# A change to a kernel

A Trainium2 kernel in raw Bass. Each change is traced through the code before it is run; then its result is given, and at the end why.

## The inputs

From the reference program:

~~~python
D_MODEL = 1024
BATCH = 1
SEQ = 512
DEPTH = 2
CHUNK = 64
N_MIXERS = 3
ROPE_THETA = 10000.0
NORM_EPS = 1e-6
D_FF = 2816
FFN_RES = 0.5
A_HEADS = 16
A_KV_HEADS = 2
A_HEAD_DIM = 64
A_WINDOW = 128
A_WIN_CHUNKS = A_WINDOW // CHUNK
B_HEADS = 16
B_Q_LORA = 384
B_KV_LORA = 256
B_NOPE = 64
B_ROPE = 32
B_V = 64
Q_BLOCK = 128
C_HEADS = 16
C_HEAD_DIM = 64
C_PREV_CHUNKS = 8
C_REL_CLIP = 128
N_A = len(range(0, DEPTH, N_MIXERS))
N_B = len(range(1, DEPTH, N_MIXERS))
N_C = len(range(2, DEPTH, N_MIXERS))
kernel_name = "hybrid_chunk_causal_swa_mla_relbias_macaron"
_drawn_inputs = setup_inputs
def setup_inputs(seed: int = 0) -> dict:
    key = jax.random.key(seed)
    ks = iter(jax.random.split(key, 32))
    f32 = jnp.float32
    def dense(shape, fan_in):
        return jax.random.normal(next(ks), shape, f32) * (fan_in ** -0.5)
    def gain(shape):
        return jnp.ones(shape, f32) + 0.05 * jax.random.normal(next(ks), shape, f32)
    x = jax.random.normal(next(ks), (BATCH, SEQ, D_MODEL), f32)
    return {
        "x": x,
        "ffn1_norm": gain((DEPTH, D_MODEL)),
        "ffn1_w_gate_up": dense((DEPTH, D_MODEL, 2 * D_FF), D_MODEL),
        "ffn1_w_down": dense((DEPTH, D_FF, D_MODEL), D_FF),
        "mix_norm": gain((DEPTH, D_MODEL)),
        "ffn2_norm": gain((DEPTH, D_MODEL)),
        "ffn2_w_gate_up": dense((DEPTH, D_MODEL, 2 * D_FF), D_MODEL),
        "ffn2_w_down": dense((DEPTH, D_FF, D_MODEL), D_FF),
        "a_w_in": dense((N_A, D_MODEL, (A_HEADS + 2 * A_KV_HEADS) * A_HEAD_DIM), D_MODEL),
        "a_sinks": 0.5 * jax.random.normal(next(ks), (N_A, A_HEADS), f32),
        "a_w_out": dense((N_A, A_HEADS * A_HEAD_DIM, D_MODEL), A_HEADS * A_HEAD_DIM),
        "b_w_in": dense((N_B, D_MODEL, B_Q_LORA + B_KV_LORA + B_ROPE), D_MODEL),
        "b_q_norm": gain((N_B, B_Q_LORA)),
        "b_kv_norm": gain((N_B, B_KV_LORA)),
        "b_w_q_up": dense((N_B, B_Q_LORA, B_HEADS * (B_NOPE + B_ROPE)), B_Q_LORA),
        "b_w_kv_up": dense((N_B, B_KV_LORA, B_HEADS * (B_NOPE + B_V)), B_KV_LORA),
        "b_w_out": dense((N_B, B_HEADS * B_V, D_MODEL), B_HEADS * B_V),
        "c_w_in": dense((N_C, D_MODEL, 3 * C_HEADS * C_HEAD_DIM), D_MODEL),
        "c_rel_bias": 0.5 * jax.random.normal(next(ks), (N_C, 2 * C_REL_CLIP + 1, C_HEADS), f32),
        "c_w_out": dense((N_C, C_HEADS * C_HEAD_DIM, D_MODEL), C_HEADS * C_HEAD_DIM),
        "final_norm": gain((D_MODEL,)),
    }
def setup_inputs(seed=0):
    import zlib
    import numpy as np
    out = dict(_drawn_inputs(seed))
    spreads = {}
    factors = {'mix_norm': 3.292, 'a_sinks': 64.0, 'b_q_norm': 8.0, 'b_kv_norm': 6.095}
    for name, (base, spread) in spreads.items():
        noise = np.random.default_rng([zlib.crc32(name.encode()), seed]).standard_normal(out[name].shape)
        drawn = base * np.exp(spread * noise) if base else spread * noise
        out[name] = __import__('jax').numpy.asarray(drawn.astype(out[name].dtype))
    for name, factor in factors.items():
        out[name] = (out[name] * factor).astype(out[name].dtype)
    return out
~~~

## The kernel

This version passes the check below. Parts that the changes do not touch are left out, as marked.

~~~python
from contextlib import ExitStack
import numpy as np
import concourse.bass as bass
from concourse import mybir
F32 = mybir.dt.float32
F32R = mybir.dt.float32r
ALU = mybir.AluOpType
ACT = mybir.ActivationFunctionType
AX = mybir.AxisListType
P = 128
D = 1024
S = 512
F = 2816
KD = D // P
TT = S // P
LAYERS = 2
# ... lines 17 to 19 left out
HD = 64
HEADS = 16
PAIRS = HEADS // 2
ROPE_B = 32
QD = HD + ROPE_B
KQ, KKV = 384 // P, 256 // P
KV_HEADS = 4
KV_COLS = KV_HEADS * 2 * HD
KV_BLOCKS = HEADS // KV_HEADS
# ... lines 29 to 31 left out
GROUPS = [(0, 8), (8, 8), (16, F // P - 16)]
SLOTS = 4
AHEAD = 3
FIRST = TT * 2
C_ID, C_CA = 0, P
C_SA, C_TB, C_END = C_CA + S, C_CA + 2 * S, C_CA + 3 * S
G_FFN1, G_MIX, G_FFN2, G_FIN = 0, LAYERS * KD, 2 * LAYERS * KD, 3 * LAYERS * KD
G_Q, G_KV, G_ROWS = G_FIN + KD, G_FIN + KD + KQ, G_FIN + KD + KQ + KKV
def weight_blocks():
    out = []
    ffn = []
# ... lines 43 to 55 stand in the diff
NORMS = 3 * LAYERS + 1 + 2
def block_a(n0, c):
    return n0 + (c if c < 1 else c + 1)
def angles(dim):
    inv = np.float32(1.0) / np.float32(10000.0) ** (np.arange(0, dim, 2, dtype=np.float32) / np.float32(dim))
    return inv.astype(np.float32)[:, None] * np.arange(S, dtype=np.float32)[None, :]
def constants():
# ... lines 63 to 69 left out
    c[HD:QD, C_TB:C_TB + S] = np.tile(np.cos(b), (2, 1))
# ... lines 71 to 73 left out
FFN_BLOCKS = 2 * F // P + len(GROUPS) * KD
def rings():
    def four(count):
        return [((3, 4, 0, 1)[i % 4], 4) for i in range(count)]
    def two(count):
        return [((0, 1)[i % 2], 2) for i in range(count)]
# ... lines 80 to 86 stand in the diff
def kv_raw(w, slot):
    return w[:, slot, :, :].rearrange("p k m -> p (k m)")
def kv_interleaved(w, slot):
    return kv_raw(w, slot).rearrange("p (r t f) -> p r t f", t=2, f=HD)
def kv_parted(w, slot):
    return kv_raw(w, slot).rearrange("p (t r f) -> p r t f", t=2, f=HD)
def kv_weights(w, slot, part, c):
    at = (part * KKV + c) * KV_HEADS * HD
# ... lines 95 to 97 left out
def build(nc, x, gains, weights, a_sinks, consts, out):
    (ffn1_gu, ffn1_d, ffn2_gu, ffn2_d, a_in, a_out, b_in, b_qup, b_kvup, b_out) = weights
    with ExitStack() as ctx:
        def sb(name, shape, dt=F32):
            return ctx.enter_context(nc.sbuf_tensor(name, shape, dt))
        def sem(name):
            return ctx.enter_context(nc.semaphore(name))
        xT = sb("xT", [P, KD, S])
        with ExitStack() as shared:
            v_b = shared.enter_context(nc.sbuf_tensor("v_b", [P, TT, HEADS * HD], F32))
            pt_2 = shared.enter_context(nc.sbuf_tensor("pt_2", [P, 2, TT, S], F32))
            kt_b = [shared.enter_context(nc.sbuf_tensor(f"kt_{e}", [P, PAIRS, S], F32)) for e in range(2)]
# ... lines 110 to 113 left out
        lat_hi = sb("lat_hi", [P, KQ + KKV, S], F32R)
        lat_lo = sb("lat_lo", [P, KQ + KKV, S], F32R)
# ... lines 116 to 118 left out
        xg = sb("xg", [P, 2, S])
        acc = sb("acc", [P, S])
        sq = sb("sq", [P, 2, S])
        r_x = sb("r_x", [P, S])
        m_q = sb("m_q", [P, S])
        r_kv = sb("r_kv", [P, S])
        diag = sb("diag", [P, TT, P])
        cst = sb("cst", [P, C_END])
        ones = sb("ones", [P, P])
# ... lines 128 to 133 stand in the diff
        def view(at, *shape):
            size = int(np.prod(shape))
            v = work[:, at:at + size]
            return v.rearrange("p (a b) -> p a b", a=shape[0]) if len(shape) == 2 else v
        gs, sg, sgr, hid = (view(2 * S * i, 2, S) for i in range(4))
        x_tok, xgf = view(0, TT, D), view(0, KD, S)
# ... lines 140 to 147 left out
        lt = view(10 * P, 2, S)
        qt_b, k_pe = view(20 * P, 2, S), view(20 * P + 2 * S, S)
# ... lines 150 to 176 left out
        evac_done = sem("evac_done")
        misc_full = sem("misc_full")
        misc_free = sem("misc_free")
# ... lines 180 to 185 left out
        h_ready = sem("h_ready")
        acc_done = sem("acc_done")
        pow_done = sem("pow_done")
        nstep = sem("nstep")
# ... lines 190 to 197 left out
        rot_done = sem("rot_done")
# ... lines 199 to 212 left out
        bmask = sem("bmask")
        bmax = sem("bmax")
        kv_full = sem("kv_full")
# ... lines 216 to 221 stand in the diff
        fin_v = sem("fin_v")
        fin_s = sem("fin_s")
        block = ctx.enter_context(nc.Block())
        def repeat(eng, count, body, first=False, last=False):
# ... lines 226 to 240 left out
        def _(sp):
            sp.dma_start(cst[:, 0:P], consts[:, 0:P]).then_inc(c_in, 16)
            def load_x(q):
                c = slice(q * D // 4, (q + 1) * D // 4)
                sp.dma_start(x_tok[:, :, c], x[0].rearrange("(t p) d -> p t d", p=P)[:, :, c]).then_inc(x_in[q], 16)
            for q in range(3):
                load_x(q)
            def slot_free(n, d=0):
                sp.wait_ge(split_done, n + 4 * d + 1)
            def load(n, d, src):
                slot_free(n, d)
                k, m = BLOCKS[n]
                dst = kv_raw(w_raw, n % SLOTS).rearrange("p (k m) -> p k m", k=KKV) if m == KV_COLS else w_raw[:, n % SLOTS, 0:k, 0:m]
                sp.dma_start(dst, src).then_inc(raw_in[n % SLOTS], 16)
            def cols(w, col, m):
                return w.rearrange("(k p) c -> p k c", p=P)[:, :, bass.ds(col, m)]
            def ffn(n, w_gu, w_d):
# ... lines 258 to 268 left out
            def square(n, w):
                def step(s, d):
                    for j in range(4):
                        load(n + 4 * s + j, d, cols(w, (4 * s + j) * P + d * (4 * P), P))
                repeat(sp, KD // 4, step)
                return n + KD
# ... lines 275 to 279 left out
            def swap(c):
                sp.wait_ge(evac_done, block_a(k_block, c) + FIRST + 1)
                if c >= 2:
                    sp.wait_ge(sine_done, c - 1)
                for x in range(4):
                    y = x ^ 1
                    sp.dma_start(swapped[c % 2][x * ROPE_B:(x + 1) * ROPE_B, :],
                                 raw_a[y * ROPE_B:(y + 1) * ROPE_B, c % 2, :]).then_inc(swap_in[c % 2], 16)
            for j in range(2, 2 + PAIRS + KD):
                if j < 2 + PAIRS:
                    load(k_block + j, 0, cols(a_in[0], (j - 2) * P, P))
                else:
                    load(k_block + j, 0, cols(a_out[0], (j - 2 - PAIRS) * P, P))
                if j == 6:
                    swap(0)
                elif 8 <= j < 8 + PAIRS:
                    swap(j - 7)
# ... lines 297 to 315 stand in the diff
            assert n == len(BLOCKS)
            for i in range(TT):
                for half in range(2):
                    if half == 0:
                        sp.wait_ge(fin_v, i + 1)
                    else:
                        sp.wait_ge(fin_s, i + 1)
                    sp.dma_start(out[0, i * P:(i + 1) * P, half * S:(half + 1) * S],
                                 o_stage[:, (2 * i + half) * S:(2 * i + half + 1) * S]).then_inc(y_out, 16)
            sp.wait_ge(y_out, 16 * 2 * TT)
        @block.gpsimd
        def _(pool):
# ... lines 328 to 334 left out
            def power(m):
                pool.wait_ge(misc_free, m + 1)
                g.tensor_tensor(st[:, 1, :], st[:, 0, :], mhalf[:, :], ALU.pow).then_inc(pow_done, 1)
            def ffn(n, m):
                for _, tiles in GROUPS:
                    t = count["tiles"]
                    def body(s, d, t=t):
                        for j in range(2):
                            pool.wait_ge(silu_done, t + 2 * s + j + 1 + 2 * d)
                            g.tensor_tensor(sgr[:, j, :], sg[:, j, :], r_x[:, :], ALU.mult).then_inc(sgr_done, 1)
# ... lines 345 to 349 left out
            def rotate(c, n, raw, cos, t2, dst):
                pool.wait_ge(evac_done, n + FIRST + 1)
                g.tensor_tensor(dst, raw, cos, ALU.mult).then_inc(t1_done, 1)
                pool.wait_ge(t1_done, c + 1)
                pool.wait_ge(sine_done, c + 1)
                g.tensor_tensor(dst, dst, t2, ALU.add).then_inc(rot_done, 1)
# ... lines 356 to 362 left out
            n += 2 + PAIRS
            power(M_A)
            n += KD
# ... lines 366 to 382 stand in the diff
        @block.scalar
        def _(act):
            a = nc.scalar
            act.dma_start(xg[0:G_ROWS, 0, 0:P], gains).then_inc(c_in, 16)
            act.dma_start(sink[:, :], a_sinks.partition_broadcast(P)).then_inc(t_in, 16)
            def high(n, d=0):
                if n >= len(BLOCKS):
                    return
                k, m = BLOCKS[n]
                act.wait_ge(raw_in[n % SLOTS], loaded(n) + 16 * d)
                if n >= SLOTS:
                    act.wait_ge(pe_done, n + 4 * d + FIRST - SLOTS + 1)
                sl = n % SLOTS
                if m == KV_COLS:
                    last = a.activation(kv_parted(w_hi, sl), kv_interleaved(w_raw, sl), ACT.Copy)
                else:
                    last = a.activation(w_hi[:, sl, 0:k, 0:m], w_raw[:, sl, 0:k, 0:m], ACT.Copy)
                if m == QD:
                    last = a.activation(behind(w_hi, sl, k), exchanged(w_raw, sl, k), ACT.Copy)
                last.then_inc(hi_done, 1)
            count = {"sq": 0, "add": ADDS_START, "tiles": 0}
            def squared(src, first):
# ... lines 405 to 407 left out
                c = count["add"]
                act.wait_ge(acc_done, c - 1)
                a.activation(sq[:, (c + 1) % 2, :], src, ACT.Square).then_inc(sq_done, 1)
                count["add"] += 1
            def gained_high(dst, src, gain, block, first):
# ... lines 413 to 421 stand in the diff
            def ffn(n, gain):
                for gi, (_, tiles) in enumerate(GROUPS):
                    t = count["tiles"]
                    def up(s, d, n=n, t=t):
                        for j in range(2):
                            blk, tile = n + 4 * s + 2 * j, t + 2 * s + j
                            high(blk + AHEAD, d)
                            act.wait_ge(evac_done, blk + 4 * d + FIRST + 1)
                            a.activation(sg[:, j, :], gs[:, j, :], ACT.Silu).then_inc(silu_done, 1)
                            high(blk + 1 + AHEAD, d)
                            act.wait_ge(evac_done, blk + 4 * d + FIRST + 2)
                            a.activation(y_hi[:, bass.ds(2 * s + j + 2 * d, 1), :], hid[:, j:j + 1, :],
                                         ACT.Copy).then_inc(hid_hi, 1)
# ... lines 435 to 438 left out
            def head_pair_out(p):
                act.wait_ge(o_full, p + 1)
                a.activation(y_hi[:, bass.ds(p % PAIRS, 1), :] if isinstance(p, int) else
                             y_hi[:, bass.ds(p - PAIRS, 1), :],
                             OB[:, :].rearrange("p (a s) -> p a s", a=1), ACT.Copy).then_inc(o_hi, 1)
            act.wait_ge(g_done, 1)
            for k in range(KD):
                act.wait_ge(pe_done, k + 1)
                a.activation(h_hi[:, k, :], bank[k % 2][:, :], ACT.Copy, scale=gT[:, G_FFN1 + k:G_FFN1 + k + 1])
                a.activation(xT[:, k, :], bank[k % 2][:, :], ACT.Copy).then_inc(evac_done, 1)
# ... lines 449 to 451 left out
            for k in range(SQ_START, KD):
                act.wait_ge(evac_done, k + 1)
# ... lines 454 to 462 left out
            for p in range(PAIRS + 1):
                if p > 0:
                    for e in range(2):
                        act.wait_ge(t_full, 2 * (p - 1) + e + 1)
                        a.activation(pt_a[:, e, :], SC[e][:, :], ACT.Copy).then_inc(pt_done, 1)
                if p + 1 < PAIRS:
                    high(n + 3 + p + AHEAD)
                if p < PAIRS:
                    for e in range(2):
                        act.wait_ge(mx_ready, 2 * p + e + 1)
                        for i in range(TT):
                            a.activation(p_a[e][:, i * P:(i + 1) * P], SC[e][:, i * P:(i + 1) * P], ACT.Exp,
                                         bias=sm[:, e, 1, i:i + 1], scale=SCALE_A,
                                         accum_out=sm[:, e, 3, i:i + 1])
                        a.activation(sm[:, e, 2, :], sm[:, e, 1, :], ACT.Exp,
                                     bias=sink[:, 2 * p + e:2 * p + e + 1]).then_inc(exp_done, 1)
                if p > 0:
                    head_pair_out(p - 1)
# ... lines 481 to 492 stand in the diff
                    if half == 0:
                        act.wait_ge(kv_full, 3 * g + 3)
                    else:
                        act.wait_ge(pe_done, n + g + FIRST + 1)
                    for i in range(2):
# ... lines 498 to 504 stand in the diff
                for b, tiles in enumerate(S_BANKS):
                    act.wait_ge(t_full, T_B + 3 * h + b + 1)
                    for i in tiles:
                        last = a.activation(
                            pt_b[h % 3][:, 0:i + 1, i * P:(i + 1) * P],
                            TB[b][:, S_AT[i]:S_AT[i] + (i + 1) * P].rearrange("p (j q) -> p j q", j=i + 1),
                            ACT.Copy)
                    last.then_inc(pt_done, 1)
            def exponentials(h):
                for b, tiles in enumerate(S_BANKS):
                    act.wait_ge(mx_ready, 2 * PAIRS + 3 * h + b + 1)
                    for i in tiles:
                        last = a.activation(p_b[h % 2][:, P_AT[i]:P_AT[i] + (i + 1) * P],
                                            SC[b][:, S_AT[i]:S_AT[i] + (i + 1) * P], ACT.Exp,
                                            bias=sm[:, 0, 1, i:i + 1], scale=SCALE_B,
                                            accum_out=sm[:, 0, 2, i:i + 1])
                    last.then_inc(exp_done, 1)
            high(n + AHEAD)
            for h in range(HEADS):
# ... lines 524 to 537 stand in the diff
                squared(xT[:, k, :], k == 0)
            act.wait_ge(evac_done, n - 1 + FIRST + 1)
            a.activation(xg[:, 0, :], xT[:, KD - 1, :], ACT.Square).then_inc(act_sq, 1)
            act.wait_ge(nstep, 4 * NORMS)
            for i in range(TT):
                act.wait_ge(fin_full, TT + i + 1)
                a.activation(o_stage[:, (2 * i + 1) * S:(2 * i + 2) * S], FIN[TT + i][:, :], ACT.Copy,
                             scale=st[:, 5, i:i + 1]).then_inc(fin_s, 1)
        @block.vector
        def _(dve):
            v = nc.vector
            count = {"h": 0, "sq": 0, "add": 0, "stat": 0, "n": 0, "tiles": 0, "sstep": 0}
            def low(n, d=0):
                if n >= len(BLOCKS):
                    return
                k, m = BLOCKS[n]
                dve.wait_ge(hi_done, n + 4 * d + 1)
                sl = n % SLOTS
                if m == KV_COLS:
                    last = v.tensor_tensor(kv_parted(w_lo, sl), kv_interleaved(w_raw, sl),
                                           kv_parted(w_hi, sl).bitcast(F32), ALU.subtract)
                else:
                    last = v.tensor_tensor(w_lo[:, sl, 0:k, 0:m], w_raw[:, sl, 0:k, 0:m],
                                           w_hi[:, sl, 0:k, 0:m].bitcast(F32), ALU.subtract)
                if m == QD:
                    last = v.tensor_tensor(behind(w_lo, sl, k), exchanged(w_raw, sl, k),
                                           behind(w_hi, sl, k).bitcast(F32), ALU.subtract)
                last.then_inc(split_done, 1)
            def product(n, d=0):
                dve.wait_ge(pe_done, n + 4 * d + FIRST + 1)
                return bank[RING[n][0]]
            def added(first):
# ... lines 570 to 575 left out
                v.tensor_tensor(acc[:, :], acc[:, :], sq[:, (c + 1) % 2, :], ALU.add).then_inc(acc_done, 1)
                count["add"] += 1
            def gained_low(hi, lo, src, gain, first):
                c = count["h"]
                dve.wait_ge(hhi_done, c + 1)
                v.scalar_tensor_tensor(lo, src, gT[:, gain:gain + 1], hi.bitcast(F32),
                                       ALU.mult, ALU.subtract).then_inc(h_ready, 1)
                count["h"] += 1
                added(first)
            def refine():
                count["n"] += 1
                dve.wait_ge(nstep, count["n"])
            def rms_values(m, width, spread=True, between=None):
                dve.wait_ge(misc_full, m + 1)
                v.tensor_scalar(st[:, 0, :], MISC[:, 0:TT], 1.0 / width, EPS, ALU.mult, ALU.add).then_inc(misc_free, 1)
                if between is not None:
                    between()
                dve.wait_ge(pow_done, count["stat"] + 1)
                v.tensor_tensor(st[:, 2, :], st[:, 1, :], st[:, 1, :], ALU.mult).then_inc(nstep, 1)
                refine()
                v.tensor_tensor(st[:, 3, :], st[:, 2, :], st[:, 0, :], ALU.mult).then_inc(nstep, 1)
                refine()
                v.tensor_scalar(st[:, 4, :], st[:, 3, :], -0.5, 1.5, ALU.mult, ALU.add).then_inc(nstep, 1)
                refine()
                v.tensor_tensor(st[:, 5, :], st[:, 4, :], st[:, 1, :], ALU.mult).then_inc(nstep, 1)
                refine()
                if spread:
                    for i in range(TT):
                        last = v.tensor_scalar(diag[:, i, :], ident, st[:, 5, i:i + 1], None, ALU.mult)
                    last.then_inc(diag_ready, 1)
                count["stat"] += 1
            def rms_spread(m, dst):
# ... lines 608 to 616 stand in the diff
                    if gain is not None and keep:
                        dve.wait_ge(evac_done, n + j + FIRST + 1)
                        v.tensor_scalar(xgf[:, j, :], xT[:, j, :], gT[:, gain + j:gain + j + 1], None,
                                        ALU.mult).then_inc(xg_ready, 1)
                        if j:
                            added(j == 1)
                    elif gain is not None and j:
                        gained_low(h_hi[:, j - 1, :], h_lo[:, j - 1, :], xT[:, j - 1, :], gain + j - 1, j == 1)
                if gain is not None and not keep:
                    gained_low(h_hi[:, KD - 1, :], h_lo[:, KD - 1, :], xT[:, KD - 1, :], gain + KD - 1, False)
                return n + KD
            def ffn(n, m, gain, keep=False):
                for gi, (_, tiles) in enumerate(GROUPS):
                    t = count["tiles"]
                    def up(s, d, n=n, t=t, norm=gi == 0):
                        def hidden_low(j):
                            dve.wait_ge(hid_hi, t + 2 * s + j + 2 * d + 1)
                            at = bass.ds(2 * s + j + 2 * d, 1)
                            v.tensor_tensor(y_lo[:, at, :], hid[:, j:j + 1, :],
                                            y_hi[:, at, :].bitcast(F32), ALU.subtract).then_inc(hid_ready, 1)
                        for j in range(2):
# ... lines 638 to 643 left out
                            v.tensor_tensor(gs[:, j, :], b[:, :], r_x[:, :], ALU.mult).then_inc(evac_done, 1)
# ... lines 645 to 649 left out
                            v.tensor_tensor(hid[:, j, :], b[:, :], sgr[:, j, :], ALU.mult).then_inc(evac_done, 1)
# ... lines 651 to 660 left out
            def pair_out(p):
                dve.wait_ge(o_hi, p + 1)
                at = bass.ds(p % PAIRS if isinstance(p, int) else p - PAIRS, 1)
                v.tensor_tensor(y_lo[:, at, :], OB[:, :].rearrange("p (a s) -> p a s", a=1),
                                y_hi[:, at, :].bitcast(F32), ALU.subtract).then_inc(a_ready, 1)
            v.memset(st[:, :, :], 0.0).then_inc(split_done, SLOTS)
# ... lines 667 to 669 left out
            for j in range(KD):
                dve.wait_ge(evac_done, j + 1)
                v.scalar_tensor_tensor(h_lo[:, j, :], xT[:, j, :], gT[:, G_FFN1 + j:G_FFN1 + j + 1],
                                       h_hi[:, j, :].bitcast(F32), ALU.mult, ALU.subtract).then_inc(h_ready, 1)
                if j == 0:
                    v.tensor_tensor(acc[:, :], xT[:, j, :], xT[:, j, :], ALU.mult).then_inc(dsq_done, 1)
                elif j < SQ_START:
                    if j == 3:
                        dve.wait_ge(acc_done, 1)
                    v.tensor_tensor(sq[:, j % 2, :], xT[:, j, :], xT[:, j, :], ALU.mult).then_inc(dsq_done, 1)
# ... lines 680 to 682 left out
                    v.tensor_tensor(acc[:, :], acc[:, :], sq[:, j % 2, :], ALU.add).then_inc(acc_done, 1)
# ... lines 684 to 686 left out
            for k in range(SQ_START, KD):
                dve.wait_ge(sq_done, k - SQ_START + 1)
                dve.wait_ge(acc_done, k - 1)
                v.tensor_tensor(acc[:, :], acc[:, :], sq[:, k % 2, :], ALU.add).then_inc(acc_done, 1)
# ... lines 691 to 695 left out
            def scaled_a(c):
                b = product(block_a(n, c))
                if c >= 2:
                    dve.wait_ge(rot_done, c - 1)
                v.tensor_tensor(raw_a[:, c % 2, :], b[:, :], r_x[:, :], ALU.mult).then_inc(evac_done, 1)
            def sine_a(c):
                dve.wait_ge(swap_in[c % 2], 64 * (c // 2 + 1))
                sw = swapped[c % 2][:, :]
                v.tensor_tensor(sw, sw, sin_a, ALU.mult).then_inc(sine_done, 1)
# ... lines 705 to 710 left out
            v.tensor_tensor(vpad[:, CHUNK:CHUNK + S], b[:, :], r_x[:, :], ALU.mult).then_inc(evac_done, 1)
# ... lines 712 to 721 left out
            dve.wait_ge(rot_done, 1)
# ... lines 723 to 727 left out
            for p in range(PAIRS + 1):
                if p + 1 < PAIRS:
                    scaled_a(2 + p)
                if p < PAIRS:
                    for e in range(2):
# ... lines 733 to 739 left out
                        v.tensor_scalar(sm[:, e, 1, :], sm[:, e, 4, :], -1.0, None, ALU.mult).then_inc(mx_ready, 1)
# ... lines 741 to 743 left out
                if p < PAIRS:
                    for e in range(2):
                        dve.wait_ge(exp_done, 2 * p + e + 1)
                        step_done(v.tensor_tensor(sm[:, e, 4, :], sm[:, e, 3, :], sm[:, e, 2, :], ALU.add))
                        step_done(v.reciprocal(sm[:, e, 5, :], sm[:, e, 4, :]))
                        pe3 = p_a[e].rearrange("p (i k) -> p i k", i=TT)
                        v.tensor_tensor(pe3, pe3, sm[:, e, 5, :].unsqueeze(2).to_broadcast([P, TT, P]),
                                        ALU.mult).then_inc(p_ready, 1)
                if p > 0:
                    pair_out(p - 1)
# ... lines 754 to 793 stand in the diff
                    for e in range(2):
                        rows = slice(e * HD, (e + 1) * HD)
                        last = v.tensor_tensor(kt_b[e][0:HD, 2 * g + pair, :], KB[pair][rows, :], r_kv[rows, :],
                                               ALU.mult)
                    last.then_inc(evac_done if pair else k_evac, 1)
            def maxima(h):
                for bk, tiles in enumerate(S_BANKS):
# ... lines 801 to 805 left out
                    at = 3 * h + bk + 1
                    dve.wait_ge(bmask, at)
# ... lines 808 to 811 left out
                    dve.wait_ge(bmax, at)
                    c = S_COLS[bk]
                    v.tensor_scalar(sm[:, 0, 1, c], sm[:, 0, 0, c], -SCALE_B, None, ALU.mult).then_inc(mx_ready, 1)
            def probabilities(h):
                for bk, tiles in enumerate(S_BANKS):
                    dve.wait_ge(exp_done, 2 * PAIRS + 3 * h + bk + 1)
                    c = S_COLS[bk]
                    v.reciprocal(sm[:, 0, 3, c], sm[:, 0, 2, c]).then_inc(brec, 1)
                    dve.wait_ge(brec, 3 * h + bk + 1)
                    for i in tiles:
# ... lines 822 to 833 stand in the diff
            for h in range(HEADS):
                if h + 1 < HEADS:
                    scaled_q(h + 1, n)
                maxima(h)
                if h + 1 < HEADS:
                    low(n + h + 1 + AHEAD)
# ... lines 840 to 848 stand in the diff
                dve.wait_ge(fin_full, i + 1)
                v.tensor_scalar(o_stage[:, 2 * i * S:(2 * i + 1) * S], FIN[i][:, :], st[:, 5, i:i + 1], None,
                                ALU.mult).then_inc(fin_v, 1)
        @block.tensor
        def _(pe):
            t = nc.tensor
            count = {"h": 0, "stat": 0, "acc": 0, "tiles": 0}
            def products(n, d, hi, lo, ready=None, base=0, part=None):
                k = BLOCKS[n][0]
                c0, c1 = part or (0, k)
                at, lag = RING[n]
                b = bank[at]
                if c0 == 0:
                    pe.wait_ge(split_done, n + 4 * d + SLOTS + 1)
                    pe.wait_ge(evac_done, n + 4 * d + FIRST + 1 - lag)
# ... lines 864 to 872 left out
            def sums(m, blocks, more=None):
                count["acc"] += blocks - 1
                pe.wait_ge(acc_done, count["acc"])
                if m:
                    pe.wait_ge(misc_free, m)
                if more is not None:
                    pe.wait_ge(act_sq, 1)
                for i in range(TT):
                    col, tok = MISC[:, i:i + 1], slice(i * P, (i + 1) * P)
                    last = t.matmul(col, acc[:, tok], ones[:, 0:1], start=True, stop=more is None)
                    if more is not None:
                        last = t.matmul(col, more[:, tok], ones[:, 0:1], start=False, stop=True)
                last.then_inc(misc_full, 1)
            def spread(m):
                count["stat"] += 1
                pe.wait_ge(diag_ready, count["stat"])
                pe.wait_ge(misc_free, m)
                for i in range(TT):
                    last = t.matmul(MISC[:, i * P:(i + 1) * P], ones[:, :], diag[:, i, :], start=True, stop=True)
                last.then_inc(misc_full, 1)
            def normed(n, j, between=None, at=5):
                if j == 0:
                    products(n, 0, h_hi, h_lo, h_ready, count["h"])
                    count["h"] += KD
                elif between is None:
                    products(n + j, 0, h_hi, h_lo)
                else:
                    products(n + j, 0, h_hi, h_lo, part=(0, at))
                    between()
                    products(n + j, 0, h_hi, h_lo, part=(at, KD))
            def square(n, ready, base, begun=0):
                def step(s, d):
                    for j in range(begun if s == 0 else 0, 4):
                        products(n + 4 * s + j, d, y_hi, y_lo, *((ready, base) if j == 0 else ()))
                repeat(pe, KD // 4, step, first=begun > 0)
                return n + KD
            def ffn(n, m):
# ... lines 910 to 931 left out
            t.transpose(MISC[:, 0:G_ROWS], xg[0:G_ROWS, 0, 0:P], ident[0:G_ROWS, 0:G_ROWS]).then_inc(g_full, 1)
            for j in range(KD):
                if j % 2 == 0:
                    pe.wait_ge(x_in[j // 2], 16)
                if j >= 2:
                    pe.wait_ge(evac_done, j - 1)
# ... lines 938 to 947 left out
            pe.wait_ge(evac_done, n + 1 + FIRST + 1)
# ... lines 949 to 958 left out
            def scores_a(p):
                pe.wait_ge(rot_done, 2 + p)
# ... lines 961 to 985 left out
            def out_part(n, base, c0, c1):
                products(n, 0, y_hi, y_lo, a_ready, base, part=(c0, c1))
# ... lines 988 to 1005 left out
            out_part(out_a, 0, 6, 7)
            out_part(out_a + 1, 0, 6, 7)
            for j in range(2):
                out_part(out_a + j, 0, 7, 8)
            n = square(out_a, a_ready, 0, begun=2)
            n = ffn(n, M_A)
            n = ffn(n, M_A + 2)
# ... lines 1013 to 1022 stand in the diff
                    pe.wait_ge(evac_done, n + g - (1 if pair else 2) + FIRST + 1)
                else:
                    pe.wait_ge(k_evac, g)
                wh, wl = ([kv_weights(w, (n + g) % SLOTS, 0, c)[:, pair * P:(pair + 1) * P] for c in range(KKV)]
                          for w in (w_hi, w_lo))
                b = KB[pair][:, :]
                for c in range(KKV):
                    hi, lo = lat_hi[:, KQ + c, :], lat_lo[:, KQ + c, :]
# ... lines 1031 to 1034 left out
            def values(n, g, half):
                if g > 1:
                    pe.wait_ge(v_evac, 2 * (g - 2) + half + 1)
                wh, wl = ([kv_weights(w, (n + g) % SLOTS, 1, c) for c in range(KKV)] for w in (w_hi, w_lo))
                for i in range(2):
                    tok = slice((2 * half + i) * P, (2 * half + i + 1) * P)
                    b = VB[g % 2][half][:, i * KV_HEADS * HD:(i + 1) * KV_HEADS * HD]
                    for c in range(KKV):
                        hi, lo = lat_hi[:, KQ + c, tok], lat_lo[:, KQ + c, tok]
                        t.matmul(b, hi, wh[c], start=c == 0, stop=False)
                        t.matmul(b, lo, wh[c], start=False, stop=False)
# ... lines 1046 to 1069 stand in the diff
                            last = t.transpose(TB[b][:, S_AT[i] + j * P:S_AT[i] + (j + 1) * P],
                                               p_b[h % 2][:, P_AT[i] + j * P:P_AT[i] + (j + 1) * P], ident)
                    last.then_inc(t_full, 1)
            def outputs(p, tiles):
# ... lines 1074 to 1076 left out
                for j in tiles:
                    for e in range(2):
                        h = 2 * p + e
                        last = t.matmul(OB[e * HD:(e + 1) * HD, j * P:S], v_b[:, j, h * HD:(h + 1) * HD],
# ... lines 1081 to 1087 stand in the diff
                for pair in range(2):
# ... lines 1089 to 1098 stand in the diff
                    products(n + h + 1, 0, lat_hi, lat_lo)
                else:
                    out_part(out_b, PAIRS, 0, 5)
                scores(h)
# ... lines 1103 to 1108 left out
            out_part(out_b, PAIRS, 5, 6)
            outputs(PAIRS - 2, (1, 2, 3))
            pe.wait_ge(exp_done, 2 * PAIRS + 3 * HEADS)
            out_part(out_b + 1, PAIRS, 0, 6)
            transposes(HEADS - 1)
            out_part(out_b + 2, PAIRS, 0, 6)
# ... lines 1115 to 1123 stand in the diff
                pe.wait_ge(xg_ready, 4 * (half + 1))
                for i in range(TT):
                    if half * TT + i == TT + 3:
                        pe.wait_ge(fin_v, 1)
                    for j in range(4):
                        last = t.transpose(FIN[half * TT + i][:, j * P:(j + 1) * P],
                                           xgf[:, 4 * half + j, i * P:(i + 1) * P], ident)
# ... lines 1131 to 1156 left out
~~~

## The check

Each version is built for the chip and then run in the instruction-level simulator with its race detector on. The run must end, and the outputs must be finite and agree with the reference within bounds. A version can fail by a data race, a semaphore race, a deadlock, NaN or inf, wrong values, a read of memory that it has not written, or a refusal by the build. The simulator fills memory that was never written with NaN and refuses most reads of bytes that still belong to an earlier tile.

## Change 1, to the kernel above

~~~diff
--- before.py
+++ after.py
@@ -43,13 +43,14 @@
     for _, tiles in GROUPS:
         ffn += [(KD, P)] * (2 * tiles) + [(tiles, P)] * KD
     out += ffn + [(KD, P)] * (2 + PAIRS) + [(KD, P)] * KD + ffn
-    out += ffn + [(KD, P)] * 5 + [(KD, QD)] + [(KKV, KV_COLS)] * KV_BLOCKS + [(KQ, QD)] * HEADS + [(KD, P)] * KD + ffn
+    out += ffn + [(KD, P)] * KKV + [(KD, QD)] + [(KD, P)] * KQ + [(KKV, KV_COLS)] * KV_BLOCKS + [(KQ, QD)] * HEADS + [(KD, P)] * KD + ffn
     return out
 M_A = 4
 M_B = M_A + 6
 M_F = M_B + 4
 R_B = 1 + PAIRS
-STAT_KV = 7
+LAT = (KQ, KQ + 1, None, 0, 1, 2)
+M_Q = M_B + 2
 T_B = 2 * PAIRS
 SQ_START = KD // 2
 ADDS_START = KD - 1
@@ -80,7 +81,7 @@
     def late(count):
         return [((0, 3, 4, 5)[i % 4], 4) for i in range(count)]
     out = four(FFN_BLOCKS) + two(2 + PAIRS + KD) + four(2 * FFN_BLOCKS)
-    out += two(6) + [(0, 1)] * (KV_BLOCKS + HEADS + 1) + late(KD + FFN_BLOCKS - KD)[1:] + two(KD)
+    out += two(6) + [(0, 1)] * KV_BLOCKS + [(2, 4), (0, 2)] + [(0, 1)] * (HEADS - 1) + late(KD + FFN_BLOCKS - KD)[1:] + two(KD)
     assert len(out) == len(BLOCKS)
     return out
 RING = rings()
@@ -128,6 +129,7 @@
         gT = sb("gT", [P, G_ROWS])
         sink = sb("sink", [P, HEADS])
         st = sb("st", [P, 6, TT])
+        s_kv = sb("s_kv", [P, TT])
         mhalf = sb("mhalf", [P, TT])
         sm = sb("sm", [P, 2, 6, TT])
         work = sb("work", [P, 8 * S + 3 * (CHUNK + S) + 3 * S])
@@ -216,6 +218,7 @@
         k_evac = sem("k_evac")
         v_evac = sem("v_evac")
         kpe_in = sem("kpe_in")
+        skv_ready = sem("skv_ready")
         brec = sem("brec")
         act_sq = sem("act_sq")
         fin_full = sem("fin_full")
@@ -297,19 +300,23 @@
             n += PAIRS + KD
             n = ffn(n, ffn2_gu[0], ffn2_d[0])
             n = ffn(n, ffn1_gu[1], ffn1_d[1])
-            for j in range(5):
-                load(n + j, 0, cols(b_in[0], j * P, P))
-            load(n + 5, 0, cols(b_in[0], 5 * P - HD, QD))
+            for j, chunk in enumerate(LAT):
+                if chunk is None:
+                    load(n + j, 0, cols(b_in[0], 5 * P - HD, QD))
+                else:
+                    load(n + j, 0, cols(b_in[0], chunk * P, P))
             n += 6
             for g in range(KV_BLOCKS):
+                if g == 2:
+                    sp.wait_ge(rot_done, R_B + 1)
+                    for e in range(2):
+                        for half in range(2):
+                            sp.dma_start(kt_b[e][HD + half * ROPE_B:HD + (half + 1) * ROPE_B, :, :],
+                                         k_pe[HD:QD, :].unsqueeze(1).to_broadcast([ROPE_B, PAIRS, S])
+                                         ).then_inc(kpe_in, 16)
                 load(n + g, 0, cols(b_kvup[0], g * KV_COLS, KV_COLS))
             n += KV_BLOCKS
             for h in range(HEADS):
-                if h == 3:
-                    sp.wait_ge(rot_done, R_B + 1)
-                    for e in range(2):
-                        sp.dma_start(kt_b[e][HD:QD, :, :],
-                                     k_pe[HD:QD, :].unsqueeze(1).to_broadcast([ROPE_B, PAIRS, S])).then_inc(kpe_in, 16)
                 load(n + h, 0, cols(b_qup[0], h * QD, QD))
             n = square(n + HEADS, b_out[0])
             n = ffn(n, ffn2_gu[1], ffn2_d[1])
@@ -366,17 +373,13 @@
             n = ffn(n, M_A + 2)
             n = ffn(n, M_B - 2)
             power(M_B)
-            power(M_B + 2)
             pr = slice(HD, QD)
-            pool.wait_ge(pow_done, 7)
-            pool.wait_ge(evac_done, n + 5 + FIRST + 1)
+            pool.wait_ge(pow_done, 6)
+            pool.wait_ge(evac_done, n + 2 + FIRST + 1)
             g.tensor_tensor(k_pe[pr, :], k_pe[pr, :], xg[pr, 0, :], ALU.add).then_inc(rot_done, 1)
-            n += 6 + KV_BLOCKS
-            for h in range(HEADS):
-                pool.wait_ge(evac_done, n + h + FIRST + 1)
-                g.tensor_tensor(qt_b[pr, h % 2, :], qt_b[pr, h % 2, :], xg[pr, h % 2, :],
-                                ALU.add).then_inc(rot_done, 1)
-            n += HEADS
+            pool.wait_ge(rot_done, R_B + 1)
+            power(M_Q)
+            n += 6 + KV_BLOCKS + HEADS
             power(M_F)
             n += KD
             n = ffn(n, M_F + 2)
@@ -413,9 +416,10 @@
                 act.wait_ge(evac_done, block + FIRST + 1)
                 a.activation(dst, src, ACT.Copy, scale=gT[:, gain:gain + 1]).then_inc(hhi_done, 1)
                 squared(src, first)
-            def square(n, gain):
+            def square(n, gain, begun=0):
                 for j in range(KD):
-                    high(n + j + AHEAD)
+                    if j >= begun:
+                        high(n + j + AHEAD)
                     if gain is not None:
                         gained_high(h_hi[:, j, :], xT[:, j, :], gain + j, n + j, j == 0)
                 return n + KD
@@ -481,12 +485,14 @@
             n = square(n + 2 + PAIRS, G_FFN2)
             n = ffn(n, G_FFN1 + KD)
             n = ffn(n, G_MIX + KD)
-            for k in range(6):
+            at = 0
+            for k, chunk in enumerate(LAT):
                 high(n + k + AHEAD)
-                if k < KQ + KKV:
-                    gained_high(lat_hi[:, k, :], lt[:, k % 2, :], G_Q + k, n + k, k in (0, KQ))
+                if chunk is not None:
+                    gained_high(lat_hi[:, chunk, :], lt[:, at % 2, :], G_Q + chunk, n + k, chunk in (0, KQ))
+                    at += 1
             n += 6
-            act.wait_ge(nstep, 4 * STAT_KV)
+            act.wait_ge(skv_ready, 1)
             for g in range(KV_BLOCKS):
                 high(n + g + AHEAD)
                 for half in range(2):
@@ -498,7 +504,7 @@
                         tile = 2 * half + i
                         last = a.activation(v_b[:, tile, g * KV_HEADS * HD:(g + 1) * KV_HEADS * HD],
                                             VB[g % 2][half][:, i * KV_HEADS * HD:(i + 1) * KV_HEADS * HD],
-                                            ACT.Copy, scale=st[:, 5, tile:tile + 1])
+                                            ACT.Copy, scale=s_kv[:, tile:tile + 1])
                     last.then_inc(v_evac, 1)
             n += KV_BLOCKS
             def transposed(h):
@@ -524,14 +530,15 @@
                 if h + 1 < HEADS:
                     high(n + h + 1 + AHEAD)
                 exponentials(h)
+                if h >= 4 and h % 2 == 0:
+                    head_pair_out(PAIRS + h // 2 - 2)
                 if h > 0:
                     transposed(h - 1)
-                if h >= 4 and h % 2 == 0:
-                    head_pair_out(PAIRS + h // 2 - 2)
+            head_pair_out(2 * PAIRS - 2)
             transposed(HEADS - 1)
-            for p in range(PAIRS - 2, PAIRS):
-                head_pair_out(PAIRS + p)
-            n = square(n + HEADS, G_FFN2 + KD)
+            high(n + HEADS + AHEAD)
+            head_pair_out(2 * PAIRS - 1)
+            n = square(n + HEADS, G_FFN2 + KD, 1)
             n = ffn(n, None)
             for k in range(KD - 1):
                 act.wait_ge(evac_done, n - KD + k + FIRST + 1)
@@ -608,9 +615,10 @@
                 dve.wait_ge(misc_full, m + 1)
                 v.tensor_copy(dst[:, :], MISC[:, :]).then_inc(misc_free, 1)
                 dve.wait_ge(misc_free, m + 1)
-            def square(n, factor, gain=None, keep=False):
+            def square(n, factor, gain=None, keep=False, begun=0):
                 for j in range(KD):
-                    low(n + j + AHEAD)
+                    if j >= begun:
+                        low(n + j + AHEAD)
                     b = product(n + j)
                     v.scalar_tensor_tensor(xT[:, j, :], b[:, :], factor, xT[:, j, :],
                                            ALU.mult, ALU.add).then_inc(evac_done, 1)
@@ -754,40 +762,39 @@
             n = square(n + 2 + PAIRS, 1.0, G_FFN2)
             n = ffn(n, M_A, G_FFN1 + KD)
             n = ffn(n, M_A + 2, G_MIX + KD)
-            def latent(k):
+            def latent(k, at):
+                chunk = LAT[k]
                 b = product(n + k)
-                if k >= 2:
+                if at >= 2:
                     dve.wait_ge(sq_done, count["sq"] - 1)
-                v.tensor_tensor(lt[:, k % 2, :], b[:, :], r_x[:, :], ALU.mult).then_inc(evac_done, 1)
+                v.tensor_tensor(lt[:, at % 2, :], b[:, :], r_x[:, :], ALU.mult).then_inc(evac_done, 1)
                 dve.wait_ge(evac_done, n + k + FIRST + 1)
                 low(n + k + AHEAD)
-                gained_low(lat_hi[:, k, :], lat_lo[:, k, :], lt[:, k % 2, :], G_Q + k, k in (0, KQ))
+                gained_low(lat_hi[:, chunk, :], lat_lo[:, chunk, :], lt[:, at % 2, :], G_Q + chunk, chunk in (0, KQ))
             pr = slice(HD, QD)
             def with_table(dst, r, count):
                 v.tensor_tensor(dst[:, :], table_b, r[:, :], ALU.mult).then_inc(mq_ready, 1)
                 dve.wait_ge(mq_ready, count)
             rms_values(M_B - 2, D)
             rms_spread(M_B - 1, r_x)
-            latent(0)
-            for k in range(1, KQ):
-                latent(k)
-            rms_values(M_B, KQ * P)
-            latent(KQ)
-            rms_spread(M_B + 1, m_q)
-            latent(4)
-            with_table(m_q, m_q, 1)
-            with_table(r_kv, r_x, 2)
-            low(n + 5 + AHEAD)
+            latent(0, 0)
+            latent(1, 1)
+            with_table(r_kv, r_x, 1)
+            low(n + 2 + AHEAD)
             def position_key():
-                b = product(n + 5)
+                b = product(n + 2)
                 v.tensor_tensor(k_pe[pr, :], b[pr, :], r_kv[pr, :], ALU.mult)
                 v.tensor_tensor(xg[pr, 0, :], b[QD:P, :], r_kv[QD:P, :], ALU.mult).then_inc(evac_done, 1)
-            rms_values(M_B + 2, KKV * P, between=position_key)
+            rms_values(M_B, KKV * P, between=position_key)
+            v.tensor_copy(s_kv[:, :], st[:, 5, :]).then_inc(skv_ready, 1)
+            latent(3, 2)
+            rms_spread(M_B + 1, r_kv)
+            latent(4, 3)
+            latent(5, 4)
             n += 6
             def scaled_q(h, n):
                 b = product(n + h)
-                v.tensor_tensor(qt_b[0:QD, h % 2, :], b[0:QD, :], m_q[0:QD, :], ALU.mult)
-                v.tensor_tensor(xg[pr, h % 2, :], b[QD:P, :], m_q[QD:P, :], ALU.mult).then_inc(evac_done, 1)
+                v.tensor_tensor(qt_b[:, h % 2, :], b[:, :], m_q[:, :], ALU.mult).then_inc(evac_done, 1)
             def scaled_k(g):
                 for pair in range(2):
                     dve.wait_ge(kv_full, 3 * g + pair + 1)
@@ -822,12 +829,14 @@
                         pv = p_b[h % 2][:, P_AT[i]:P_AT[i] + (i + 1) * P]
                         last = v.tensor_scalar(pv, pv, sm[:, 0, 3, i:i + 1], None, ALU.mult)
                     last.then_inc(p_ready, 1)
-            low(n + AHEAD)
-            rms_spread(M_B + 3, r_kv)
             for g in range(KV_BLOCKS):
-                if g:
-                    low(n + g + AHEAD)
+                low(n + g + AHEAD)
                 scaled_k(g)
+                if g == 0:
+                    rms_values(M_Q, KQ * P)
+                if g == 1:
+                    rms_spread(M_Q + 1, m_q)
+                    with_table(m_q, m_q, 2)
             n += KV_BLOCKS
             low(n + AHEAD)
             scaled_q(0, n)
@@ -840,9 +849,10 @@
                 probabilities(h)
                 if h >= 4 and h % 2 == 0:
                     pair_out(PAIRS + h // 2 - 2)
-            for p in range(PAIRS - 2, PAIRS):
-                pair_out(PAIRS + p)
-            n = square(n + HEADS, 1.0, G_FFN2 + KD)
+            pair_out(2 * PAIRS - 2)
+            low(n + HEADS + AHEAD)
+            pair_out(2 * PAIRS - 1)
+            n = square(n + HEADS, 1.0, G_FFN2 + KD, begun=1)
             n = ffn(n, M_F, G_FIN, keep=True)
             rms_values(M_F + 2, D, spread=False)
             for i in range(TT):
@@ -1013,10 +1023,10 @@
             normed(n, 0)
             sums(M_B - 2, KD)
             normed(n, 1, lambda: spread(M_B - 1))
-            normed(n, 2)
-            normed(n, 3, lambda: sums(M_B, KQ), 6)
-            normed(n, 4, lambda: spread(M_B + 1))
-            normed(n, 5, lambda: sums(M_B + 2, KKV), 6)
+            normed(n, 2, lambda: sums(M_B, KKV), 6)
+            normed(n, 3, lambda: spread(M_B + 1))
+            normed(n, 4)
+            normed(n, 5)
             n += 6
             def key_pair(n, g, pair):
                 if g == 0 or pair == 1:
@@ -1046,24 +1056,22 @@
                         last = t.matmul(b, hi, wl[c], start=False, stop=c == KKV - 1)
                 last.then_inc(pe_done if half else kv_full, 1)
             def scores(h):
-                pe.wait_ge(rot_done, R_B + 2 + h)
+                pe.wait_ge(evac_done, q_0 + h + FIRST + 1)
                 for b, tiles in enumerate(S_BANKS):
                     if h == 0:
                         pe.wait_ge(v_evac, 2 * KV_BLOCKS)
-                        pe.wait_ge(kpe_in, 32)
+                        pe.wait_ge(kpe_in, 64)
                     else:
                         pe.wait_ge(exp_done, 2 * PAIRS + 3 * (h - 1) + b + 1)
                     for i in tiles:
                         last = t.matmul(SC[b][:, S_AT[i]:S_AT[i] + (i + 1) * P],
-                                        qt_b[0:QD, h % 2, i * P:(i + 1) * P],
-                                        kt_b[h % 2][0:QD, h // 2, 0:(i + 1) * P], start=True, stop=True)
+                                        qt_b[:, h % 2, i * P:(i + 1) * P],
+                                        kt_b[h % 2][:, h // 2, 0:(i + 1) * P], start=True, stop=True)
                     last.then_inc(s_full, 1)
             def transposes(h):
                 for b, tiles in enumerate(S_BANKS):
                     pe.wait_ge(p_ready, 2 * PAIRS + 3 * h + b + 1)
-                    if h == 0:
-                        pe.wait_ge(misc_free, M_F)
-                    else:
+                    if h > 0:
                         pe.wait_ge(pt_done, T_B + 3 * (h - 1) + b + 1)
                     for i in tiles:
                         for j in range(i + 1):
@@ -1081,7 +1089,7 @@
                                         pt_b[h % 3][:, j, j * P:S], start=j == 0, stop=j == TT - 1)
                 if tiles[-1] == TT - 1:
                     last.then_inc(o_full, 1)
-            count["h"] += KQ + KKV
+            count["h"] += KKV
             pe.wait_ge(h_ready, count["h"])
             for g in range(KV_BLOCKS):
                 pe.wait_ge(split_done, n + g + SLOTS + 1)
@@ -1089,10 +1097,15 @@
                     key_pair(n, g, pair)
                 values(n, g, 0)
                 if g == 0:
-                    spread(M_B + 3)
+                    sums(M_Q, KQ)
                 values(n, g, 1)
+                if g == 1:
+                    spread(M_Q + 1)
             n += KV_BLOCKS
-            out_b = n + HEADS
+            out_b, q_0 = n + HEADS, n
+            count["h"] += KQ
+            pe.wait_ge(h_ready, count["h"])
+            pe.wait_ge(misc_free, M_F)
             products(n, 0, lat_hi, lat_lo)
             for h in range(HEADS):
                 if h + 1 < HEADS:
@@ -1115,9 +1128,7 @@
             outputs(PAIRS - 1, (0, 1, 2, 3))
             out_part(out_b + 3, PAIRS, 0, 6)
             for j in range(4):
-                out_part(out_b + j, PAIRS, 6, 7)
-            for j in range(4):
-                out_part(out_b + j, PAIRS, 7, 8)
+                out_part(out_b + j, PAIRS, 6, 8)
             n = square(out_b, a_ready, PAIRS, begun=4)
             n = ffn(n, M_F)
             def back(half):
~~~

### Trace

1. Hunks in order.
- `weight_blocks`: the layer-1 latent blocks become KKV=2 of (8,128), one QD, then KQ=3 of (8,128). `LAT`=(3,4,None,0,1,2), `M_Q`=M_B+2, `STAT_KV` gone.
- `rings`: q block 0 gets (2,4), q block 1 gets (0,2).
- New SBUF `s_kv` (16 bytes a partition) and new semaphore `skv_ready`.
- SP: the `b_in` loads follow `LAT`; four `k_pe` copies into `kt_b` rows 64..127 are issued before KV load g=2.
- Pool: `power(M_Q)` moves behind the key rotation; the per-head q rotation is removed.
- ACT: `lat_hi` and `lt` indices, `s_kv` scale, `head_pair_out` order, early `high`, `begun=1`.
- DVE: latent order, `r_kv` as key table, `s_kv` copy, full-height `qt_b`, stats for q inside the KV loop, early `low`.
- PE: sums and spreads moved, `scores` over 128 rows, `h_ready` split, `misc_free` wait moved, out parts (6,8).

2. Block list. Old: 5+1+4+16; new: 2+1+3+4+16, also 26. Ring: old `two(6)` plus 21; new 4+2+15=21. The 15 (0,1) entries cover q 2..15 and output block 0, so `late(...)[1:]` still starts at output block 1. SP loads column chunks 3,4, QD, 0,1,2, matching shapes. Closed.

3. Latents, with n the first of the six. DVE calls `latent(0,0)`, `latent(1,1)`, key, `latent(3,2)`, `latent(4,3)`, `latent(5,4)`. ACT's `at` runs 0,1,skip,2,3,4. Both sides select the same `lt[:, at % 2, :]` and the same `chunk`; gain `G_Q + 3` is `G_KV`. For at=2 the DVE waits `sq_done` at count-1, so the square of at=0 has read `lt[0]`. Evacuation order is n, n+1, n+2 (key), n+3..n+5, so `evac_done` counts stand for the right blocks.

4. Does a new `acc` start overwrite what PE still sums? `sums(M_B, KKV)` is inside block n+2, before that block's final `pe_done`. The chunk-0 restart waits for the evacuation in `latent(3,2)`, after `product(n+3)`. PE matmuls complete in order, so the sums have finished. The adds are 1 and then 2, against `blocks - 1` of 1 and 2. Closed; the first lines of `squared` and `added` are left out, but any restart follows that evacuation.

5. Does the first statistics step form a cycle? DVE `rms_values(M_B)` waits `misc_full`, bumps `misc_free`, then `position_key` needs `pe_done` of n+2. PE needs only the add of `latent(1,1)` for the sums, then completes n+2. Pool `power(M_B)` waits `misc_free` M_B+1, and is the sixth power, fitting `pow_done, 6`. PE `spread(M_B + 1)` in block n+3 needs `diag_ready`, which comes before DVE asks for product n+3. No cycle.

6. `r_kv` first holds table times `r_x` (`mq_ready` 1). `position_key` reads it, then `rms_spread(M_B + 1, r_kv)` overwrites it behind strict-FIFO DVE work and a `misc_full` wait. The `misc_full` wait orders the read before the write here, since PE's spread waits for `diag_ready`, which DVE gives after `position_key`; the dependent table read is fenced by `mq_ready`. `m_q` is spread, self-waited on `misc_free`, then multiplied with `mq_ready` 2.

7. `s_kv`: the copy reads `st[:,5,:]` after the last `refine()`. ACT waits `skv_ready` 1 before `scale=s_kv[:, tile:tile + 1]`. The next `st[:,5,:]` write, for M_Q, follows DVE's own `evac_done` wait in `latent(3,2)`, whose increment comes after the copy. `diag` is rewritten only after `rms_spread(M_B+1)` saw the spread finished.

8. KV loop. PE waits `h_ready` for two more latents, chunks 3 and 4, exactly those that `key_pair` and `values` read. At g=0, `sums(M_Q, KQ)` waits `misc_free` M_B+2, given by `rms_spread(M_B+1)`. DVE then takes `rms_values(M_Q)`; Pool reaches its seventh power after rotation, `rot_done` being 9+1=10. At g=1 PE spreads and DVE copies, making `misc_free` M_B+4=M_F. DVE `low` at g=1 needs `high`, which needs `pe_done` of g=0; PE reaches it without waiting for that low. Closed.

9. Weight splits: latent calls give n+3,n+4; the key line n+5; then n+6,n+7,n+8; KV g=0 gives n+9. None repeats or is missed.

10. Do the early `kt_b` copies strike live data? `kt_b` belongs to `shared`; lines 110 to 113 are left out. Visible buffers without h and y come to: xT 16, shared 64, lat 20, weights about 48, work about 29, the rest about 26 KiB, roughly 203, so h and y (64 KiB) must overlay `shared`. `head_pair_out` writes y pair 0 at h=4, while `v_b` and `pt_b` remain live for later heads; y can therefore only lie over `kt_b`, whose pair 0 is finished then. The y reads of the preceding FFN precede block n on PE, and the DMA waits `rot_done`, which follows block n+2. The live h buffers are thus not its target. This is a strong inference, not a printed line.

11. Four copies of +16 give 64, the count in `kpe_in, 64`. They read `k_pe[HD:QD]` after rotation, and write rows 64..95 and 96..127; `scaled_k` writes rows 0..63. Every row read by the 128-row contraction is written. SP stalls at g=2 only on a key from block n+2, whose loads are already issued.

12. Values: old q was cos part plus exchanged sin part, dotted with `k_pe`. Now rows 64..95 and 96..127 carry the two addends against two copies of `k_pe`: the same sum. `m_q` has the table on all 128 rows, and `b` has 128 rows since `b[QD:P]` was already in use.

13. `qt_b` reuse: `scaled_q(h+1)` waits the product of h+1, issued on PE after `scores(h-1)`, the last reader of that slot. `scores(h)` waits `evac_done` for q_0+h, with the only evacuation increment after the full write. q_0 is assigned before the first call.

14. Bank 2 for q block 0: is its former content free? The `bank` list is left out. Bank 2 is in no earlier ring, and the `misc_free, M_F` wait moved from `transposes(0)` to just before `products(n, 0, lat_hi, lat_lo)`, which fits MISC being there. That wait covers the last MISC read. `transposes(0)` follows p_ready, hence scores(0), hence evacuation of bank 2. q block 1 in bank 0, lag 2, waits for the last KV evacuation, which includes both key pairs.

15. ACT order at h=4: `head_pair_out` now precedes `transposed(3)`. The tail shows `outputs(PAIRS - 2, (1, 2, 3))` before `transposes(HEADS - 1)`. If the left-out loop lines have that order, `outputs(0)` needs heads 0 and 1 only, whose copies ended at h=2; no cycle. `pt_b[h % 3]` reuse becomes ordered by ACT as well.

16. Tail: `head_pair_out(14)` waits outputs issued before `transposes(15)`. DVE does `pair_out(14)` before `low(out_b+3)`; ACT does `high(out_b+3)` after `transposed(15)`, whose PE inputs need none of that low. `begun=1` skips the duplicate. Parts (6,8) read y 6 and 7 through the `a_ready` form already used for (0,6), in separate banks 0,3,4,5; no group is split wrongly.

17. No fault follows from the printed lines. The riskiest accesses are q block 0 in bank 2, closed by `pe.wait_ge(misc_free, M_F)`, and the early `kt_b` copies, closed by `sp.wait_ge(rot_done, R_B + 1)` with y idle. The forecast is a pass, with the unseen bank list and loop order as the remaining risk.

Verdict before the run: it passes the check (chance of passing: 86 in 100).

### Result

The version passed the check. It also gave the right result on a Trainium2 chip.

## Why change 1 passed

A near version failed with a data race:

~~~text
RaceCondition: Serialization hazard (Pool instruction with Q7 core 4 reading SBUF partitions 64-79 then Pool instruction with Q7 core 0 reading SBUF partitions 64-79): the earlier instruction is Pool instruction #99 and engine Pool is only synchronized with Pool instructions through #98 when the current instruction issues; two Q7 cores both reading, or both writing, the same 16 SBUF partitions at the same time can corrupt data and hang the Pool engine (seen on trn2 hardware). Make the Pool engine wait for the earlier instruction's completion before it issues the current one.
Earlier instruction:
[cut]
~~~

From that version to this one:

~~~diff
--- before.py
+++ after.py
@@ -375,6 +375,8 @@
             power(M_B)
             pr = slice(HD, QD)
+            pool.wait_ge(pow_done, 6)
             pool.wait_ge(evac_done, n + 2 + FIRST + 1)
             g.tensor_tensor(k_pe[pr, :], k_pe[pr, :], xg[pr, 0, :], ALU.add).then_inc(rot_done, 1)
+            pool.wait_ge(rot_done, R_B + 1)
             power(M_Q)
             n += 6 + KV_BLOCKS + HEADS
~~~

The easiest place to break is Pool, where `power(M_B)` stands beside the key rotation. `power` works from partition 0, so Q7 core 4 reads partitions 64-79 of `st` and `mhalf`. The rotation starts at `pr = slice(HD, QD)`, partition 64, so core 0 reads 64-79. By the message, two cores both reading, or both writing, the same 16 partitions can corrupt data and hang Pool unless it waits for the earlier instruction's completion.

The `evac_done` wait does not supply that. `position_key` is the `between` of `rms_values(M_B, ...)` and runs before DVE waits on `pow_done`, so its increment can arrive while the power is unfinished. `pool.wait_ge(pow_done, 6)` closes the gap; `power(M_B)` is the sixth power, the old 7 having counted `power(M_B + 2)`.

The near version lacks this wait and fails with core 4 reading, then core 0. The message's order names `power(M_B)` and then the rotation: the other pair, rotation and then `power(M_Q)`, would be core 0 and then core 4.

The near version also lacks `pool.wait_ge(rot_done, R_B + 1)`, count 10, which orders the rotation before `power(M_Q)`, cores 0 then 4. `misc_free` there comes from `rms_values(M_Q, KQ * P)` on DVE, after the `low` of KV block 2 in `latent(5, 4)`, and SP loads that block only after its own `rot_done` wait. So in the printed code the rotation is already finished by then, and the wait states that order on Pool directly. A version lacking only this second wait was not run.

The trace in hindsight. The outcome was right, but steps 5 and 8 passed the deciding place on counts and cycles alone; no step asked which Q7 cores read partitions 64-79. Step 17 therefore named other accesses as riskiest.

Step 5, "PE needs only the add": false; `sums` also has `pe.wait_ge(misc_free, m)`, here 10, met by `rms_spread(M_B - 1, r_x)`. Step 11, "SP stalls at g=2 only on a key": false; `load` also waits on `split_done` through `slot_free`.

Step 10 guessed the overlay from left-out lines. Step 14 rested on the unseen bank list, step 15 on unseen loop order. The pass settles that the early `kt_b` copies, bank 2 and the tail order caused no failure in this version; it does not confirm the guessed layout.

To carry over. When a change moves or removes Pool compute instructions, map each neighbour's Q7 cores from its operands' start partitions, and where two different cores touch the same 16 partitions find a Pool wait on the earlier one's own completion, since a wait on another engine need not imply it.
